# A change to a kernel

A Trainium2 kernel in Tile for eight cores. Each change is traced through the code before it is run; then its result is given, and at the end why.

## The inputs

From the reference program:

~~~python
D_MODEL = 2048
BATCH = 1
SEQ = 512
DEPTH = 1
D_MIX = D_MODEL
D_CONV = D_MIX // 2
CONV_WIDTH = 3
N_HEADS = 8
HEAD_DIM = 128
D_ATTN = N_HEADS * HEAD_DIM
N_KV_HEADS = 2
GQA_GROUP = N_HEADS // N_KV_HEADS
D_KV = N_KV_HEADS * HEAD_DIM
N_BRANCH = 3
CMP_LEN = 32
CMP_STRIDE = 16
CMP_HIDDEN = 256
SLC_LEN = 64
N_SLC = 16
WINDOW = 512
Q_BLOCK = 128
ROPE_THETA = 10000.0
D_FF = 4 * D_MODEL
EPS = 1e-6
FORCE_BONUS = 1e4
D_IN = 3 * D_CONV + D_ATTN + 2 * N_BRANCH * D_KV + N_BRANCH * N_HEADS
kernel_name = "hybrid_shortconv_nsa_adaln_block"
_drawn_inputs = setup_float32
def setup_float32(seed: int = 0) -> dict:
    key = jax.random.key(0)
    ks = jax.random.split(key, 24)
    f32 = jnp.float32
    def nrm(k, shape, s):
        return jax.random.normal(k, shape, f32) * s
    L = DEPTH
    return {
        "x": nrm(ks[0], (BATCH, SEQ, D_MODEL), 1.0),
        "c": nrm(ks[1], (BATCH, D_MODEL), 1.0),
        "w_ada": nrm(ks[2], (L, D_MODEL, 6 * D_MODEL), 0.5 * D_MODEL ** -0.5),
        "b_ada": nrm(ks[3], (L, 6 * D_MODEL), 0.02),
        "norm1_g": 1.0 + nrm(ks[4], (L, D_MODEL), 0.02),
        "w_in": nrm(ks[5], (L, D_MODEL, D_IN), D_MODEL ** -0.5),
        "conv_w": nrm(ks[6], (L, CONV_WIDTH, D_CONV), CONV_WIDTH ** -0.5),
        "conv_b": nrm(ks[7], (L, D_CONV), 0.02),
        "cmp_pe_k": nrm(ks[8], (L, CMP_LEN, HEAD_DIM), 0.1),
        "cmp_pe_v": nrm(ks[9], (L, CMP_LEN, HEAD_DIM), 0.1),
        "cmp_w1_k": nrm(ks[10], (L, CMP_LEN * HEAD_DIM, CMP_HIDDEN), (CMP_LEN * HEAD_DIM) ** -0.5),
        "cmp_w2_k": nrm(ks[11], (L, CMP_HIDDEN, HEAD_DIM), CMP_HIDDEN ** -0.5),
        "cmp_w1_v": nrm(ks[12], (L, CMP_LEN * HEAD_DIM, CMP_HIDDEN), (CMP_LEN * HEAD_DIM) ** -0.5),
        "cmp_w2_v": nrm(ks[13], (L, CMP_HIDDEN, HEAD_DIM), CMP_HIDDEN ** -0.5),
        "gnorm_conv_g": 1.0 + nrm(ks[14], (L, D_CONV), 0.02),
        "gnorm_attn_g": 1.0 + nrm(ks[15], (L, D_ATTN), 0.02),
        "w_out": nrm(ks[16], (L, D_MIX, D_MODEL), D_MIX ** -0.5),
        "norm2_g": 1.0 + nrm(ks[17], (L, D_MODEL), 0.02),
        "w_ff1": nrm(ks[18], (L, D_MODEL, D_FF), D_MODEL ** -0.5),
        "w_ff2": nrm(ks[19], (L, D_FF, D_MODEL), D_FF ** -0.5),
        "normf_g": 1.0 + nrm(ks[20], (D_MODEL,), 0.02),
    }
def setup_float32(seed=0):
    import zlib
    import numpy as np
    out = dict(_drawn_inputs(seed))
    spreads = {}
    factors = {'norm1_g': 7.133,
     'conv_b': 191.53,
     'cmp_pe_k': 8.0,
     'cmp_pe_v': 13.234,
     'gnorm_conv_g': 112.316,
     'gnorm_attn_g': 109.901,
     'norm2_g': 18.091,
     'normf_g': 24.011}
    for name, (base, spread) in spreads.items():
        noise = np.random.default_rng([zlib.crc32(name.encode()), seed]).standard_normal(out[name].shape)
        drawn = base * np.exp(spread * noise) if base else spread * noise
        out[name] = __import__('jax').numpy.asarray(drawn.astype(out[name].dtype))
    for name, factor in factors.items():
        out[name] = (out[name] * factor).astype(out[name].dtype)
    return out
def setup_inputs():
    return {k: jnp.asarray(v).astype(jnp.bfloat16) for k, v in setup_float32(0).items()}
~~~

## The kernel

This version passes the check below. Parts that the changes do not touch are left out, as marked.

~~~python
import numpy as np
import ml_dtypes
import concourse.bass as bass
from concourse import mybir
BF = mybir.dt.bfloat16
F32 = mybir.dt.float32
FP = mybir.dt.float16
ALU = mybir.AluOpType
ACT = mybir.ActivationFunctionType
AX = mybir.AxisListType
EPS = 1e-6
ALL = [list(range(8))]
EIGHT = ("core_a", "core_b", "hbm")
def input_shard_spec():
    return {
        "norm1_g": (None, EIGHT),
        "norm2_g": (None, EIGHT),
        "conv_w": (None, None, EIGHT),
        "conv_b": (None, EIGHT),
        "gnorm_conv_g": (None, EIGHT),
        "gnorm_attn_g": (None, EIGHT),
        "normf_g": (EIGHT,),
# ... lines 23 to 47 left out
def kernel(tc, ins, outs):
    nc = tc.nc
    V, S, G, P, SP = nc.vector, nc.scalar, nc.gpsimd, nc.tensor, nc.sync
    out = outs[0]
    ET = mybir.EngineType
# ... lines 53 to 66 left out
    def spd(after=None, **kw):
        d = SP.dma_start(**kw)
        prev = after or (last[-1] if last else None)
        if prev is not None:
            tc.add_manual_dep(
                d.ins, prev.ins.name,
                mybir.DependencyInfo(mybir.DependencyClass.NoSync, mybir.DependencyReason.SCHED_ONLY),
                reason="issue order",
            )
        last.append(d)
        return d
    def wload(o, i, depth=3):
        ins_ = spd(out=o, in_=i)
        if len(chain) >= depth:
            tc.add_manual_dep(
                ins_.ins,
                chain[-depth].ins.name,
                mybir.DependencyInfo(mybir.DependencyClass.Sync, mybir.DependencyReason.DATA),
                reason="dma depth",
            )
        chain.append(ins_)
        return ins_
    def hold(load, until):
        tc.add_manual_dep(
            load.ins, until.ins.name,
            mybir.DependencyInfo(mybir.DependencyClass.Sync, mybir.DependencyReason.DATA),
            reason="exchange first",
        )
    pending = []
    def fill(ns):
        t = 0
        while pending and t < ns:
            try:
                t += next(pending[0])
            except StopIteration:
                pending.pop(0)
    def drain(gen):
        if gen in pending:
            while pending[0] is not gen:
                fill(1)
            while pending and pending[0] is gen:
                fill(1)
    with (
# ... lines 110 to 112 left out
    ):
        def ps(tag, shape, dt=F32):
            n = {"mm": 2, "s": 3, "t": 2, "o": 1}[tag]
            return PS.tile(shape, dt, tag=tag, bufs=n, name="ps_" + tag)
        ident = K.tile([128, 128], BF, name="ident")
        idf = K.tile([128, 128], F32, name="idf")
        cc = K.tile([128, 2], F32, name="cc")
        mhalf = K.tile([128, 4], F32, name="mhalf")
        ones = K.tile([128, 1], BF, name="ones")
        epsb = K.tile([128, 1], F32, name="epsb")
        wff1 = K.tile([128, 16, 1024], BF, name="wff1")
        vec = K.tile([128, 40], F32, name="vec")
        xo = K.tile([128, 4, 256], BF, name="xo")
        g12 = K.tile([128, 2, 256], BF, name="g12")
        nfB = K.tile([128, 256], F32, name="nfB")
        m2 = K.tile([128, 4], F32, name="m2")
        e1 = K.tile([128, 8, 4], F32, name="e1")
        hb = K.tile([128, 4 * 8 * 259], BF, name="hb")
        hT = hb[:, 0:8192].bitcast(FP).rearrange("p (k t) -> p k t", k=16)
        h2T = hb[:].rearrange("p (c r f) -> p c r f", c=4, r=8)
        h2p = [K.tile([128, 259], BF, name=f"h2p{c}") for c in range(4)]
        x1b = [K.tile([128, 256], BF, name=f"x1b{c}") for c in range(4)]
        g2c = K.tile([128, 2], FP, name="g2c")
        sc = K.tile([128, 16], FP, name="sc")
        jk2 = K.tile([128, 256], BF, name="jk2")
        r2B = K.tile([128, 4, 128], F32, name="r2B")
        r2s = K.tile([128, 2, 2, 2], BF, name="r2s")
# ... lines 140 to 144 left out
        def rsq(o, ss, scale, tmp, eng=V):
            eng.tensor_scalar(out=tmp, in0=ss, scalar1=scale, scalar2=EPS, op0=ALU.mult, op1=ALU.add)
            G.tensor_tensor(out=o, in0=tmp, in1=mhalf[:, 0 : o.shape[-1]], op=ALU.pow)
        with tc.sbuf_pool(name="early", bufs=1) as E, tc.sbuf_pool(name="wk", bufs=2) as W:
            tab = E.tile([128, 1280], FP, name="tab")
            msk = E.tile([128, 256], BF, name="msk")
# ... lines 151 to 154 left out
            ycA = [E.tile([128, 8, 258], BF, name=f"ycA{h}") for h in range(2)]
            yaA = [E.tile([128, 8, 129], BF, name=f"yaA{c}") for c in range(4)]
            wgA = E.tile([128, 8, 48], BF, name="wgA")
            kvA = E.tile([128, 8, 512], FP, name="kvA")
            hidA = E.tile([128, 8, 62], BF, name="hidA")
            gA = E.tile([128, 8, 3], F32, name="gA")
            xnA = E.tile([128, 4, 8, 256], FP, tag="b16", bufs=2, name="xnA")
# ... lines 162 to 169 left out
            def ag(o, i, pat="R p f -> S p R f", a2a=False):
                s = sem.pop(0)
                kw = dict(rearrange=pat) if a2a else dict(repeat=pat)
                inc = cc1.remote_dma_broadcast_einops(o, i, remote_sem=s, **kw)
                cc1.wait_inc(s, inc, acquire=[o])
            crow = E.tile([16, 128], BF, name="crow")
            rows1 = E.tile([15, 128], BF, name="rows1")
            V.memset(rows1[:], 1.0)
            sel = E.tile([15, 4], BF, name="sel")
            rowsP = E.tile([16, 128], BF, name="rowsP")
            rows3 = E.tile([10, 128], BF, name="rows3")
            ada1 = E.tile([128, 16, 2, 256], BF, tag="b16", bufs=2, name="ada")
            xs = E.tile([128, 2, 512], BF, name="xs")
            xnS = E.tile([128, 2, 512], FP, name="xnS")
            pairF = E.tile([128, 128], F32, name="pairF")
# ... lines 185 to 188 left out
            warm = E.tile([128, 4], F32, name="warm")
# ... lines 190 to 196 left out
            def f1load(mp, depth, khs=(0, 1)):
                for kh in khs:
                    wff1_.append(wload(
                        wff1[:, 8 * kh : 8 * kh + 8, 256 * mp : 256 * mp + 256],
                        f1src[:, 8 * kh : 8 * kh + 8, 256 * mp : 256 * mp + 256],
                        depth=depth,
                    ))
# ... lines 204 to 208 left out
            def ada_load(t, js):
                ls_ = []
                for kh in range(2):
                    for n, j in js:
                        w_ = wload(
                            t[:, 8 * kh : 8 * kh + 8, n, :],
                            asrc[:, 8 * kh : 8 * kh + 8, j, bass.ds(pidS * 256, 256)],
                        )
                        ls_.append(w_)
                return ls_
            ada_load(ada1, [(0, 0), (1, 1)])
            wgp = E.tile([128, 2, 24], BF, name="wgp")
# ... lines 221 to 225 left out
            wkv = E.tile([128, 16, 256], BF, tag="w8", bufs=2, name="wkv")
# ... lines 227 to 231 left out
            wqc = [E.tile([128, 16, 128], BF, tag="wqc", bufs=4, name=f"wqc{n}") for n in range(4)]
# ... lines 233 to 237 left out
            def needs(inst, key):
                for d in cond_a[key]:
                    tc.add_manual_dep(
                        inst.ins, d.ins.name,
                        mybir.DependencyInfo(mybir.DependencyClass.Sync, mybir.DependencyReason.DATA),
                        reason="loaded under a condition",
                    )
            def either(key, out_, k_, v_):
                a_ = spd(out=out_, in_=k_, cond=isk)
                b_ = spd(after=last[-2], out=out_, in_=v_, cond=isv)
                cond_a.setdefault(key, []).append(a_)
                tc.declare_no_dep(b_.ins, a_.ins, reason="only one of the two runs")
            spd(out=msk[:], in_=d_msk[:, 0:256])
            either("pe", rowsP[:], ins["cmp_pe_k"][0, :, :], ins["cmp_pe_v"][0, :, :])
            cw1 = E.tile([128, 16, 256], BF, tag="w8", bufs=2, name="cw1")
# ... lines 253 to 276 left out
            cw2 = E.tile([128, 2, 2, 128], BF, name="cw2")
            for n, nm in enumerate(("cmp_w2_k", "cmp_w2_v")):
                spd(out=cw2[:, n, :, :], in_=ins[nm][0, :, :].rearrange("(p t) n -> p t n", p=128))
            ada2 = E.tile([128, 16, 1, 256], BF, tag="b16", bufs=2, name="ada2")
            ada_load(ada2, [(0, 2)])
            wout = E.tile([128, 16, 256], BF, tag="w8", bufs=2, name="wout")
# ... lines 283 to 285 left out
            ada3 = E.tile([128, 16, 2, 256], BF, tag="b16", bufs=2, name="ada3")
# ... lines 287 to 294 left out
            def b_of(j):
                return vec[:, j : j + 7 : 6]
            def gemv(t, pg, ns=(0, 1), lhs=None, start=True):
                lhs = lhs or (lambda kt, n, h: t[:, kt, n, h * 128 : (h + 1) * 128])
                w = pg.shape[-1]
                for kh in range(2):
                    for n in ns:
                        for kt in range(8 * kh, 8 * kh + 8):
                            for h in range(2):
                                P.matmul(
                                    pg[:, 2 * (n - ns[0]) + h, :],
                                    lhsT=lhs(kt, n, h),
                                    rhs=sc[:, kt : kt + 1].to_broadcast([128, w]),
                                    start=(start and kt == 0 and n == ns[0] and h == 0),
                                    stop=(kt == 15 and n == ns[-1] and h == 1),
                                )
                                yield 33
            def steps(g, n=1000):
                for _ in range(n):
                    if next(g, None) is None:
                        return
            jk = E.tile([128, 2, 512], BF, tag="jkz", name="jk")
            sab = E.tile([128, 2], F32, name="sab")
            rr = E.tile([128, 1], F32, name="rr")
            tmp1 = E.tile([128, 1], F32, name="tmp1")
# ... lines 320 to 341 left out
            cT = E.tile([128, 16], F32, name="cT")
            V.tensor_copy(cT[:], pc[:])
            th = E.tile([128, 16], F32, name="th")
# ... lines 345 to 356 left out
            dg = E.tile([128, 128], FP, name="dg")
            V.tensor_scalar(out=dg[:], in0=ident[:], scalar1=rr[:], scalar2=None, op0=ALU.mult)
            for q in range(2):
                pt = ps("mm", [128, 4, 128])
                for k in range(4):
                    P.matmul(
# ... lines 363 to 370 left out
            def xpiece(g):
                ag(xnA[:, g, :, :], xnS[:, g % 2, 256 * (g // 2) : 256 * (g // 2) + 256])
            xpiece(0)
            pv = ps("t", [128, 15], BF)
            P.transpose(pv[:], rows1[:], ident[0:15, 0:15])
            V.tensor_copy(vec[:, 0:14], pv[:, 0:14])
            pg = ps("t", [128, 4, 1])
            e1p = E.tile([128, 4], F32, name="e1p")
            P.matmul(pg[:, :, 0], lhsT=rows1[:], rhs=sel[:], start=True, stop=False)
            steps(gemv(ada1, pg, start=False))
            e1done = V.tensor_tensor(out=e1p[:, 0:2], in0=pg[:, 2:4, 0], in1=vec[:, 12:14], op=ALU.mult)
            V.tensor_copy(e1p[:, 2:4], pg[:, 0:2, 0])
            hold(wkv_[1], e1done)
# ... lines 384 to 400 left out
            ckv = E.tile([128, 512], FP, tag="c1", name="ckv")
            skv = E.tile([128, 512], FP, tag="c2", name="skv")
            V.tensor_scalar(out=ckv[:], in0=cosT, scalar1=cc[:, 0:1], scalar2=cc[:, 1:2], op0=ALU.mult, op1=ALU.add)
            V.tensor_scalar(out=skv[:], in0=sinT, scalar1=cc[:, 0:1], scalar2=None, op0=ALU.mult)
            def projg(w, pm, k0=0, k1=16):
                for kt in range(k0, k1):
                    P.matmul(pm[:], lhsT=w(kt), rhs=hT[:, kt, :], start=(kt == 0), stop=(kt == 15))
                    yield 263
            def rope1(pm, scale):
                u = W.tile([128, 512], FP, name="u")
                S.activation(u[:], pm[:], ACT.Copy, scale=scale)
                return u
            def rope2(u, co, si, dst):
                pr = ps("t", [128, 512])
                P.matmul(pr[:], lhsT=rotM, rhs=u[:], start=True, stop=True)
                a = W.tile([128, 512], FP, bufs=1, name="ra")
                b = W.tile([128, 512], FP, bufs=1, name="rb")
                V.tensor_tensor(out=a[:], in0=u[:], in1=co, op=ALU.mult)
                V.tensor_tensor(out=b[:], in0=pr[:], in1=si, op=ALU.mult)
                return V.tensor_tensor(out=dst, in0=a[:], in1=b[:], op=ALU.add)
            kvS = E.tile([128, 8, 512], FP, name="kvS")
            pm0 = ps("mm", [128, 512])
            pm1 = ps("mm", [128, 512])
            for k in range(4):
                steps(projg(lambda kt: wkv[:, kt, 0:128], pm0, 4 * k, 4 * k + 4))
# ... lines 426 to 432 left out
            u1_ = rope1(pm1, 1.0)
            pmq = ps("mm", [128, 512])
            gq = projg(lambda kt: wqc[0][:, kt, :], pmq)
            steps(gq, 3)
# ... lines 437 to 442 left out
            Gt = E.tile([128, 2, 2, 32], FP, name="Gt")
            G.memset(Gt[:], 0.0)
            kvc = E.tile([128, 3, 512], FP, name="kvc")
# ... lines 446 to 452 left out
            def vec2():
                pv3 = ps("t", [128, 10], BF)
                P.transpose(pv3[:], rows3[:], ident[0:10, 0:10])
                V.tensor_copy(vec[:, 14:24], pv3[:])
            pgt = ps("o", [128, 24])
            for kt in range(16):
# ... lines 459 to 463 left out
            gS = E.tile([128, 8, 3], F32, name="gS")
            S.activation(gS[:].rearrange("p r n -> p (r n)"), pgt[:], ACT.Tanh, scale=0.5)
            ag(gA[:], gS[:], "R p S f -> S p R f", a2a=True)
            hidS = E.tile([128, 8, 62], BF, name="hidS")
            phs = []
            def hid_m(t):
                ph = ps("s", [128, 93])
                for l in range(16):
                    mm = P.matmul(
                        ph[:].rearrange("p (g j) -> p g j", g=3),
                        lhsT=cw1[:, l, t:256:2], rhs=kvc[:, :, l : l + 481 : 16],
                        start=(l == 0), stop=(l == 15),
                    )
                    if t == 0 and l == 0:
                        needs(mm, "cw1")
                phs.append(ph)
            def hid_v(t):
                ph = phs[t]
                pec = E.tile([128, 1], F32, name=f"pec{t}")
                V.tensor_copy(pec[:], ph[:, 62:63])
                for g in range(2):
                    V.tensor_scalar(
                        out=hidS[:, 4 * g : 4 * g + 4, 31 * t : 31 * t + 31],
                        in0=ph[:, 31 * g : 31 * g + 31].unsqueeze(1).to_broadcast([128, 4, 31]),
                        scalar1=pec[:], scalar2=None, op0=ALU.add,
                    )
            hid_m(0)
            qT = E.tile([128, 512], FP, name="qT")
# ... lines 492 to 494 left out
            gate = E.tile([128, 4, 3], F32, name="gate")
            hid_v(1)
            ag(hidA[:], hidS[:], "R p S f -> S p R f", a2a=True)
            ycp = E.tile([128, 2, 258], BF, name="ycp")
            cv = {}
            def conv():
                pm = ps("mm", [128, 512])
                yield from projg(lambda kt: wqc[1][:, kt, :], pm)
                cv["uc"] = E.tile([128, 512], BF, tag="c1", name="ucs")
                S.copy(cv["uc"][:], pm[:])
                pm = ps("mm", [128, 512])
                yield from projg(lambda kt: wqc[2][:, kt, :], pm)
                cv["h"] = pm
                pm = ps("mm", [128, 512])
                yield from projg(lambda kt: wqc[3][:, kt, :], pm)
                cv["b"] = pm
            def conv1():
                vpad = E.tile([128, 514], BF, tag="c2", name="vpad")
                G.memset(vpad[:, 0:2], 0.0)
                V.tensor_tensor(out=vpad[:, 2:514], in0=cv["h"][:], in1=cv["uc"][:], op=ALU.mult)
                z = E.tile([128, 512], F32, tag="jkz", name="z")
                S.activation(z[:], vpad[:, 2:514], ACT.Identity, bias=vec[:, 19:20], scale=vec[:, 18:19])
                cv["z"], cv["v"] = z, vpad
            def conv2():
                z, vpad = cv["z"], cv["v"]
                for k in (1, 0):
                    V.scalar_tensor_tensor(
                        out=z[:], in0=vpad[:, k : k + 512], scalar=vec[:, 16 + k : 17 + k], in1=z[:],
                        op0=ALU.mult, op1=ALU.add,
                    )
            def conv3():
                z = cv["z"]
                V.tensor_tensor(out=z[:], in0=cv["b"][:], in1=z[:], op=ALU.mult)
                ysq = E.tile([128, 512], BF, tag="c1", name="ysq")
                S.activation(ysq[:], z[:], ACT.Square)
                V.tensor_scalar(
                    out=ycp[:, :, 0:256], in0=z[:].rearrange("p (h t) -> p h t", h=2), scalar1=vec[:, 20:21],
                    scalar2=None, op0=ALU.mult,
                )
                conv.ysq = ysq
            def conv_end():
                pq = ps("t", [128, 4])
                for c in range(4):
                    P.matmul(
                        pq[:, c : c + 1], lhsT=conv.ysq[:, c * 128 : (c + 1) * 128], rhs=ones[:],
                        start=True, stop=True,
                    )
                V.tensor_copy(ycp[:, :, 256:258], pq[:].rearrange("p (h c) -> p h c", h=2))
                for h in range(2):
                    ag(ycA[h][:], ycp[:, h, :])
            gcol = E.tile([128, 6], FP, name="gcol")
            def mod_g(n, tag):
                pg = ps(tag, [128, 2, 32])
                yield from gemv(ada2, pg, (n,))
                V.tensor_tensor(
                    out=gcol[:, 2 * n : 2 * n + 2], in0=pg[:, :, 0], in1=b_of(2 if n == 0 else 5), op=ALU.add
                )
            def bcast(n, dst, tag="t"):
                pb = ps(tag, [128, 256])
                for h in range(2):
                    P.matmul(
                        pb[:, h * 128 : (h + 1) * 128],
                        lhsT=gcol[:, 2 * n + h : 2 * n + h + 1].to_broadcast([128, 128]), rhs=identF,
                        start=True, stop=True,
                    )
                S.copy(dst, pb[:])
            def fold1(kh):
                V.tensor_tensor(
                    out=wout[:, 4 * kh : 4 * kh + 4, :], in0=wout[:, 4 * kh : 4 * kh + 4, :],
                    in1=g12[:, 0:1, :].to_broadcast([128, 4, 256]), op=ALU.mult,
                )
            def mod_n2():
                pg = ps("s", [128, 4, 32])
                yield from gemv(ada3, pg)
                V.tensor_tensor(out=m2[:, 2:4], in0=pg[:, 0:2, 0], in1=b_of(3), op=ALU.add)
                t2 = E.tile([128, 2], F32, name="t2")
                V.tensor_tensor(out=t2[:], in0=pg[:, 2:4, 0], in1=b_of(4), op=ALU.add)
                V.scalar_tensor_tensor(
                    out=m2[:, 0:2], in0=t2[:], scalar=1.0, in1=vec[:, 14:16], op0=ALU.add, op1=ALU.mult
                )
                S.copy(h2p[0][:, 128:258:129], m2[:, 2:4])
            g_conv, g_g1, g_n2 = conv(), mod_g(0, "o"), mod_n2()
            pending += [g_conv]
            kcT = E.tile([128, 32], FP, name="kcT")
            vcm = E.tile([32, 128], FP, name="vcm")
            def gelu():
                hx = E.tile([128, 2, 62], F32, name="hx")
                ha = E.tile([128, 2, 62], F32, name="ha")
                V.tensor_tensor(out=hx[:], in0=hidA[:, 0:4:2, :], in1=hidA[:, 1:4:2, :], op=ALU.add)
                V.tensor_tensor(out=ha[:], in0=hx[:], in1=hx[:], op=ALU.mult)
                V.scalar_tensor_tensor(
                    out=ha[:], in0=ha[:], scalar=1.0 / 0.044715, in1=hx[:], op0=ALU.add, op1=ALU.mult
                )
                S.activation(ha[:], ha[:], ACT.Tanh, scale=0.7978845608028654 * 0.044715)
                return hx, ha
            def gelu2(hx, ha):
                V.scalar_tensor_tensor(
                    out=Gt[:, :, :, 0:31], in0=ha[:].rearrange("p k (t j) -> p k t j", t=2), scalar=1.0,
                    in1=hx[:].rearrange("p k (t j) -> p k t j", t=2), op0=ALU.add, op1=ALU.mult,
                )
            def cmp2():
                pk = ps("s", [128, 2, 128])
                for t in range(2):
                    P.matmul(
                        pk[:, 0, 0:32], lhsT=cw2[:, 0, t, :], rhs=Gt[:, 0, t, :], start=(t == 0), stop=(t == 1)
                    )
                for t in range(2):
                    P.matmul(
                        pk[0:32, 1, :], lhsT=Gt[:, 1, t, :], rhs=cw2[:, 1, t, :], start=(t == 0), stop=(t == 1)
                    )
                S.activation(kcT[:], pk[:, 0, 0:32], ACT.Copy, scale=0.5)
                S.activation(vcm[:], pk[0:32, 1, :], ACT.Copy, scale=0.5)
            kT = {1: kvA[:, 4, :], 2: kvA[:, 6, :]}
            vN = {}
            for b, sl in ((1, 5), (2, 7)):
                vN[b] = E.tile([128, 4, 128], FP, name=f"vN{b}")
            def vtrans():
                for b, sl in ((1, 5), (2, 7)):
                    pt = ps("t", [128, 4, 128], FP)
                    for kb in range(4):
                        P.transpose(pt[:, kb, :], kvA[:, sl, kb * 128 : (kb + 1) * 128], identF)
                    S.copy(vN[b][:], pt[:])
            def busy(n):
                pw = ps("mm", [128, 512])
                for _ in range(n):
                    P.matmul(pw[:], lhsT=identF, rhs=tab[:, 0:512], start=True, stop=True)
            st = [dict() for _ in range(4)]
            ptc = E.tile([32, 4, 128], BF, name="ptc")
            def a_s(c):
                a_s1(c)
                a_s2(c)
            def a_s1(c):
                n = (c + 1) * 128
                d = st[c]
                qc = qT[:, c * 128 : (c + 1) * 128]
                d["nm"] = W.tile([128, 2], F32, name="nm")
                d["rs"] = W.tile([128, 2], F32, name="rs")
                d["p"], d["sp"] = {}, {}
                for b in (1, 2):
                    sp = ps("s", [128, n])
                    if n > 128:
                        P.matmul(sp[:, 0 : n - 128], lhsT=qc, rhs=kT[b][:, 0 : n - 128], start=True, stop=True)
                    P.matmul(sp[:, n - 128 : n], lhsT=qc, rhs=kT[b][:, n - 128 : n], start=True, stop=False)
                    P.matmul(sp[:, n - 128 : n], lhsT=ident[:], rhs=causal, start=False, stop=True)
                    d["sp"][b] = sp
            def a_s2(c):
                n = (c + 1) * 128
                d = st[c]
                for b in (1, 2):
                    sp = d["sp"][b]
                    V.tensor_reduce(out=d["nm"][:, b - 1 : b], in_=sp[:], axis=AX.X, op=ALU.max, negate=True)
                    pb = W.tile([128, n], BF, tag=f"pb{b}", name=f"pb{b}")
                    S.activation(
                        pb[:], sp[:], ACT.Exp, bias=d["nm"][:, b - 1 : b], accum_out=d["rs"][:, b - 1 : b]
                    )
                    d["p"][b] = pb
            def a_d(c):
                d = st[c]
                V.reciprocal(d["rs"][:], d["rs"][:])
                V.tensor_tensor(out=d["rs"][:], in0=d["rs"][:], in1=gate[:, c, 1:3], op=ALU.mult)
                d["dg"] = {}
                for b in (1, 2):
                    dg = W.tile([128, 128], BF, tag="dgw", bufs=4, name="dgw")
                    V.tensor_scalar(
                        out=dg[:], in0=ident[:], scalar1=d["rs"][:, b - 1 : b], scalar2=None, op0=ALU.mult
                    )
                    d["dg"][b] = dg
            def a_t(c):
                d = st[c]
                d["pt"] = {}
                for b in (1, 2):
                    pt = ps("t", [128, (c + 1) * 128])
                    for kb in range(c + 1):
                        P.matmul(
                            pt[:, kb * 128 : (kb + 1) * 128], lhsT=d["p"][b][:, kb * 128 : (kb + 1) * 128],
                            rhs=d["dg"][b][:], start=True, stop=True,
                        )
                    pts = E.tile([128, (c + 1) * 128], BF, name=f"pts{c}{b}")
                    if b == 1:
                        V.tensor_copy(pts[:], pt[:])
                    else:
                        S.copy(pts[:], pt[:])
                    d["pt"][b] = pts
            cm = {}
            def x_s():
                sp = ps("s", [128, 4, 32])
                for c in range(4):
                    P.matmul(
                        sp[:, c, :], lhsT=qT[:, c * 128 : (c + 1) * 128], rhs=kcT[:], start=True, stop=False
                    )
                    P.matmul(sp[:, c, :], lhsT=ident[:], rhs=cmpb[:, c, :], start=False, stop=True)
                nm = E.tile([128, 4], F32, name="nmc")
                rs = E.tile([128, 4], F32, name="rsc")
                V.tensor_reduce(out=nm[:], in_=sp[:], axis=AX.X, op=ALU.max, negate=True)
                pc_ = E.tile([128, 4, 32], BF, name="pcmp")
                for c in range(4):
                    S.activation(
                        pc_[:, c, :], sp[:, c, :], ACT.Exp, bias=nm[:, c : c + 1], accum_out=rs[:, c : c + 1]
                    )
                cm["p"], cm["rs"] = pc_, rs
            def x_d():
                rs = cm["rs"]
                V.reciprocal(rs[:], rs[:])
                V.tensor_tensor(out=rs[:], in0=rs[:], in1=gate[:, :, 0], op=ALU.mult)
                cm["dg"] = []
                for c in range(4):
                    dg = W.tile([128, 128], BF, tag="dgc", bufs=4, name="dgc")
                    V.tensor_scalar(out=dg[:], in0=ident[:], scalar1=rs[:, c : c + 1], scalar2=None, op0=ALU.mult)
                    cm["dg"].append(dg)
            def x_t():
                pt = ps("t", [32, 4, 128])
                for c in range(4):
                    P.matmul(pt[:, c, :], lhsT=cm["p"][:, c, :], rhs=cm["dg"][c][:], start=True, stop=True)
                S.copy(ptc[:], pt[:])
            def a_o(c):
                d = st[c]
                po = ps("mm" if c == 2 else "s", [128, 128])
                P.matmul(po[:], lhsT=vcm[:], rhs=ptc[:, c, :], start=True, stop=False)
                for b in (1, 2):
                    for kb in range(c + 1):
                        P.matmul(
                            po[:], lhsT=vN[b][:, kb, :], rhs=d["pt"][b][:, kb * 128 : (kb + 1) * 128],
                            start=False, stop=(b == 2 and kb == c),
                        )
                d["yap"] = W.tile([128, 129], BF, bufs=4, name="yap")
                d["sq"] = W.tile([128, 128], BF, bufs=4, name="sq")
                S.activation(d["sq"][:], po[:], ACT.Square)
                S.activation(d["yap"][:, 0:128], po[:], ACT.Copy, scale=vec[:, 21:22])
            def a_q(c):
                d = st[c]
                pq = ps("o", [128, 1])
                P.matmul(pq[:], lhsT=d["sq"][:], rhs=ones[:], start=True, stop=True)
                cp = V.tensor_copy(d["yap"][:, 128:129], pq[:])
                if c == 1:
                    hold(xo_, cp)
                ag(yaA[c][:], d["yap"][:])
            rc = E.tile([128, 4], F32, name="rc")
            sc4 = E.tile([128, 4], F32, name="sc4")
            tc4 = E.tile([128, 4], F32, name="tc4")
            ra = E.tile([128, 4], F32, name="ra1")
            sa4 = E.tile([128, 4], F32, name="sa4")
            ta4 = E.tile([128, 4], F32, name="ta4")
            def ra_of(c):
                for k in (c, c + 1):
                    V.tensor_reduce(
                        out=sa4[:, k : k + 1], in_=yaA[k][:, :, 128:129].rearrange("p r c -> p c r"),
                        axis=AX.X, op=ALU.add,
                    )
                rsq(ra[:, c : c + 2], sa4[:, c : c + 2], 1.0 / 1024, ta4[:, c : c + 2])
            def rc_of(h):
                k = slice(2 * h, 2 * h + 2)
                rd = V.tensor_reduce(
                    out=sc4[:, k], in_=ycA[h][:, :, 256:258].rearrange("p r c -> p c r"), axis=AX.X, op=ALU.add
                )
                if h == 0:
                    hold(wff1_[0], rd)
                rsq(rc[:, k], sc4[:, k], 1.0 / 1024, tc4[:, k])
            def gates():
                V.tensor_scalar(
                    out=gate[:], in0=gA[:, 0:8:2, :], scalar1=0.5, scalar2=0.5, op0=ALU.mult, op1=ALU.add,
                )
                vm = E.tile([128, 1], F32, name="vm")
                V.tensor_scalar(out=vm[:], in0=cmpb[:, 0, 0:1], scalar1=0.0, scalar2=None, op0=ALU.is_ge)
                V.tensor_tensor(out=gate[:, 0, 0:1], in0=gate[:, 0, 0:1], in1=vm[:], op=ALU.mult)
            fill(1000)
            vtrans()
            a_s(0)
            fill(1000)
            a_s(1)
            gates()
            fill(1900)
            a_d(0)
            a_t(0)
            ge = gelu()
            fill(1300)
            vec2()
            fill(300)
            a_d(1)
            gelu2(*ge)
            a_s(2)
            fill(1300)
            a_t(1)
            cmp2()
            fill(1300)
            conv1()
            x_s()
            a_d(2)
            fill(1300)
            a_t(2)
            a_s(3)
            fill(1300)
            x_d()
            a_d(3)
            steps(g_g1)
            x_t()
            conv2()
            fill(1600)
            a_t(3)
            drain(g_conv)
            bcast(0, g12[:, 0, :], "mm")
            a_o(0)
            a_o(1)
            conv3()
            steps(g_n2, 8)
            a_q(0)
            fold1(2)
            a_o(2)
            steps(g_n2, 8)
            a_q(1)
            fold1(3)
            steps(g_n2, 8)
            conv_end()
            steps(g_n2, 6)
            a_q(2)
            fold1(0)
            a_o(3)
            steps(g_n2, 16)
            fold1(1)
            def r2_of(hf, eng=V):
                s2 = K.tile([128, 2], F32, name=f"s2{hf}")
                r2 = K.tile([128, 2], F32, name=f"r2{hf}")
                part = h2T[:, 2 * hf : 2 * hf + 2, :, 258]
                if eng is V:
                    V.tensor_reduce(out=s2[:], in_=part, axis=AX.X, op=ALU.add)
                else:
                    s8 = K.tile([128, 2, 4], F32, name="s8")
                    eng.tensor_tensor(out=s8[:], in0=part[:, :, 0:4], in1=part[:, :, 4:8], op=ALU.add)
                    eng.tensor_tensor(out=s8[:, :, 0:2], in0=s8[:, :, 0:2], in1=s8[:, :, 2:4], op=ALU.add)
                    eng.tensor_tensor(out=s2[:], in0=s8[:, :, 0], in1=s8[:, :, 1], op=ALU.add)
                rsq(r2[:], s2[:], 1.0 / 2048, s2[:], eng)
                return r2
            def r2_bc(hf, r2):
                hi, lo = r2s[:, hf, 0, :], r2s[:, hf, 1, :]
                V.tensor_copy(hi, r2[:])
                V.tensor_tensor(out=lo, in0=r2[:], in1=hi, op=ALU.subtract)
                pr = ps("t", [128, 2, 128])
                for c in range(2):
                    for n, part in enumerate((hi, lo)):
                        P.matmul(
                            pr[:, c, :], lhsT=part[:, c : c + 1].to_broadcast([128, 128]), rhs=ident[:],
                            start=(n == 0), stop=(n == 1),
                        )
                S.copy(r2B[:, 2 * hf : 2 * hf + 2, :], pr[:])
            def o_a(c, mid=None):
                pw = ps("mm", [128, 256])
                for R in range(8):
                    if mid and R == 6:
                        mid()
                    P.matmul(
                        pw[:], lhsT=yaA[c][:, R, 0:128], rhs=wout[:, 8 + R, :],
                        start=(R == 0), stop=(R == 7),
                    )
                st[c]["pw"] = pw
            def o_u(c):
                u1 = W.tile([128, 256], F32, bufs=4, name="u1")
                V.scalar_tensor_tensor(
                    out=u1[:], in0=st[c]["pw"][:], scalar=ra[:, c : c + 1], in1=xo[:, c, :],
                    op0=ALU.mult, op1=ALU.add,
                )
                st[c]["u1"] = u1
            def o_c(c, mid=None):
                d = st[c]
                pw = ps("s", [128, 256])
                for R in range(8):
                    if mid and R == 7:
                        mid()
                    P.matmul(
                        pw[:], lhsT=ycA[c // 2][:, R, c % 2 * 128 : c % 2 * 128 + 128], rhs=wout[:, R, :],
                        start=(R == 0), stop=(R == 7),
                    )
                d["pc"] = pw
            def o_s(c):
                d = st[c]
                x1_ = V.scalar_tensor_tensor(
                    out=x1b[c][:], in0=d["pc"][:], scalar=rc[:, c : c + 1], in1=d["u1"][:], op0=ALU.mult, op1=ALU.add
                )
                if c == 1:
                    hold(wff1_[1], x1_)
                with nc.allow_low_precision(reason="partial sum of squares travels as bf16"):
                    S.activation(jk2[:], x1b[c][:], ACT.Square, accum_out=h2p[c][:, 258:259])
            def o_t(c):
                px = ps("t", [128, 2, 128], BF)
                for h in range(2):
                    P.transpose(px[:, h, :], x1b[c][:, h * 128 : (h + 1) * 128], ident[:])
                st[c]["px"] = px
            def o_h(c):
                px = st[c]["px"]
                for h in range(2):
                    V.tensor_scalar(
                        out=h2p[c][:, 129 * h : 129 * h + 128], in0=px[:, h, :], scalar1=m2[:, h : h + 1],
                        scalar2=None, op0=ALU.mult,
                    )
                ag(h2T[:, c, :, :], h2p[c][:])
            def f1(hf, m, pf=None, k0=0, k1=16):
                w = 129 if hf == 0 else 128
                pf = pf or ps("mm", [128, 2, w])
                for kt in range(k0, k1):
                    R, h = kt // 2, kt % 2
                    P.matmul(
                        pf[:], lhsT=wff1[:, kt, m * 128 : (m + 1) * 128],
                        rhs=h2T[:, 2 * hf : 2 * hf + 2, R, 129 * h : 129 * h + w],
                        start=(kt == 0), stop=(kt == 15),
                    )
                return pf
            o_a(0, lambda: a_q(3))
            o_a(1)
            V.tensor_copy(gcol[:, 4:6], vec[:, 22:24])
            ra_of(0)
            o_u(0)
            o_u(1)
            rc_of(0)
            steps(g_n2)
            bcast(2, nfB[:], "mm")
            o_c(0)
            o_s(0)
            o_c(1, lambda: o_t(0))
            o_s(1)
            o_h(0)
            o_a(2, lambda: o_t(1))
            o_h(1)
            ra_of(2)
            rc_of(1)
            o_u(2)
            o_a(3)
            o_u(3)
            o_c(2)
            o_s(2)
            o_c(3)
            o_s(3)
            o_t(2)
            o_h(2)
            pf00 = ps("s", [128, 2, 129])
            pf01 = ps("s", [128, 2, 129])
            for c in range(2):
                for kt in range(16):
                    for m, pf in enumerate((pf00, pf01)):
                        P.matmul(
                            pf[:, c, :], lhsT=wff1[:, kt, m * 128 : (m + 1) * 128],
                            rhs=h2T[:, c, kt // 2, 129 * (kt % 2) : 129 * (kt % 2) + 129],
                            start=(c + kt == 0), stop=(c + kt == 16),
                        )
                if c == 0:
                    r2a = r2_of(0)
                    o_t(3)
                    o_h(3)
                    r2_bc(0, r2a)
            r2b = r2_of(1, G)
            ctx1.__exit__(None, None, None)
        with tc.sbuf_pool(name="late", bufs=1) as L, tc.sbuf_pool(name="wk2", bufs=2) as W:
            ada4 = [W.tile([128, 4, 256], BF, tag="fo", bufs=4, name="ada4") for _ in range(4)]
            wff2 = L.tile([128, 64, 256], BF, name="wff2")
            f2src = ins["w_ff2"][0, :, :].rearrange("(k p) n -> p k n", p=128)
            wff2_ = []
            for q in range(8):
                w_ = wload(wff2[:, 8 * q : 8 * q + 8, :], f2src[:, 8 * q : 8 * q + 8, :], 20 if q > 4 else 3)
                wff2_.append(w_)
            ada4_ = [
                wload(ada4[k][:], asrc[:, 4 * k : 4 * k + 4, 5, bass.ds(pidS * 256, 256)], 20) for k in range(4)
            ]
            aT = [L.tile([128, 8, 8, 256], BF, name=f"aT{h}") for h in range(2)]
            fA = [L.tile([128, 8, 257], BF, name=f"fA{c}") for c in range(3)]
            fH = [L.tile([128, 8, 128], BF, name=f"fH{h}") for h in range(2)]
            ssl = L.tile([128, 2], F32, name="ssl")
            sA = L.tile([128, 8, 2], F32, name="sA")
            shw = L.tile([128, 8], F32, name="shw")
            with tc.collective(
                replica_groups=ALL, shared_outs=[t[:] for t in aT] + [t[:] for t in fA] + [t[:] for t in fH] + [sA[:]], sems=14
            ) as cc1:
                sem = list(cc1.sems)
                def ag2(o, i, pat):
                    s = sem.pop(0)
                    inc = cc1.remote_dma_broadcast_einops(o, i, remote_sem=s, repeat=pat)
                    cc1.wait_inc(s, inc, acquire=[o])
                def f1e(hf, m, pf, dst):
                    if hf == 0:
                        V.tensor_copy(shw[:, m : m + 1], pf[:, 0, 128:129])
                    t = W.tile([128, 2, 128], F32, name="t")
                    V.tensor_tensor(
                        out=t[:], in0=pf[:, :, 0:128], in1=r2B[:, 2 * hf : 2 * hf + 2, :], op=ALU.mult
                    )
                    rl = W.tile([128, 256], F32, name="rl")
                    S.activation(rl[:], t[:].rearrange("p a b -> p (a b)"), ACT.Relu, bias=shw[:, m : m + 1])
                    return V.tensor_tensor(out=dst, in0=rl[:], in1=rl[:], op=ALU.mult)
                def g2_a():
                    pg = ps("o", [128, 2, 1])
                    steps(gemv(None, pg, (0,), lambda kt, n, h: ada4[kt // 4][:, kt % 4, h * 128 : (h + 1) * 128]))
                    V.tensor_tensor(out=g2c[:], in0=pg[:, :, 0], in1=b_of(5), op=ALU.add)
                def g2_b():
                    pb = ps("o", [128, 256])
                    for h in range(2):
                        P.matmul(
                            pb[:, h * 128 : (h + 1) * 128],
                            lhsT=g2c[:, h : h + 1].to_broadcast([128, 128]), rhs=ident[:],
                            start=True, stop=True,
                        )
                    S.copy(g12[:, 1, :], pb[:])
                for hf in range(2):
                    for mp in range(4):
                        ap_ = W.tile([128, 2, 256], BF, tag="ap", bufs=8, name="ap")
                        for m in range(2):
                            if hf + mp == 0:
                                pf = (pf00, pf01)[m]
                            else:
                                pf = f1(hf, 2 * mp + m)
                            if hf == 0 and mp == 3 and m == 1:
                                r2_bc(1, r2b)
                            ev = f1e(hf, 2 * mp + m, pf, ap_[:, m, :])
                        if (hf, mp) == (0, 3):
                            hold(wff2_[5], ev)
                        ag2(
                            aT[hf][:, :, 2 * mp : 2 * mp + 2, :].rearrange("p r m t -> p r (m t)"),
                            ap_[:].rearrange("p m t -> p (m t)"), "R p f -> S p R f",
                        )
                def ff2(c, lo, n, rhs=None):
                    hf, off = c // 2, (c % 2) * 128
                    pf = ps("mm", [128, n])
                    order = [(R, m) for R in range(8) for m in range(8)]
                    if c == 2:
                        order.sort(key=lambda i: i[1])
                    if rhs:
                        P.matmul(pf[:], lhsT=ident[:], rhs=x1b[c][:, lo : lo + n], start=True, stop=False)
                    for R, m in order:
                        if c == 1 and (R, m) == (1, 0):
                            g2_a()
                        if c == 1 and (R, m) == (2, 0):
                            g2_b()
                        P.matmul(
                            pf[:], lhsT=aT[hf][:, R, m, off : off + 128],
                            rhs=rhs(R, m) if rhs else wff2[:, 8 * R + m, lo : lo + n],
                            start=(R + m == 0 and not rhs), stop=(R + m == 14),
                        )
                    return pf
                def scaled(R):
                    V.tensor_tensor(
                        out=aT[0][:, R, :, 0:128], in0=wff2[:, 8 * R : 8 * R + 8, 128:256],
                        in1=g12[:, 1:2, 128:256].to_broadcast([128, 8, 128]), op=ALU.mult,
                    )
                def resid(c, pf, lo, n, fp, ss):
                    tt = W.tile([128, n], F32, name=f"tt{n}")
                    V.tensor_tensor(out=tt[:], in0=pf[:], in1=g12[:, 1, lo : lo + n], op=ALU.mult)
                    V.tensor_tensor(out=tt[:], in0=tt[:], in1=x1b[c][:, lo : lo + n], op=ALU.add)
                    jk3 = W.tile([128, n], BF, name=f"jk3{n}")
                    with nc.allow_low_precision(reason="partial sum of squares travels as bf16"):
                        S.activation(jk3[:], tt[:], ACT.Square, accum_out=ss)
                    V.tensor_tensor(out=fp, in0=tt[:], in1=nfB[:, lo : lo + n], op=ALU.mult)
                def rfac(src):
                    sf = W.tile([128, 1], F32, name="sf")
                    rf = W.tile([128, 1], F32, name="rf")
                    V.tensor_reduce(out=sf[:], in_=src, axis=AX.XY, op=ALU.add)
                    S.activation(sf[:], sf[:], ACT.Sqrt, bias=epsb[:], scale=1.0 / 2048)
                    V.reciprocal(rf[:], sf[:])
                    return rf
                def store(c, q, fo):
                    return (SP, S)[q].dma_start(
                        out=out[0, c * 128 : (c + 1) * 128, 1024 * q : 1024 * q + 1024],
                        in_=fo.rearrange("p r f -> p (r f)"),
                    )
                def send(c, pf):
                    fp = W.tile([128, 257], BF, name="fp")
                    resid(c, pf, 0, 256, fp[:, 0:256], fp[:, 256:257])
                    ag2(fA[c][:], fp[:], "R p f -> S p R f")
                def final(c):
                    rf = rfac(fA[c][:, :, 256:257])
                    fos = []
                    for q in range(2):
                        fo = W.tile([128, 4, 256], BF, tag="fo", bufs=4, name="fo")
                        V.tensor_scalar(
                            out=fo[:], in0=fA[c][:, 4 * q : 4 * q + 4, 0:256], scalar1=rf[:], scalar2=None,
                            op0=ALU.mult,
                        )
                        fos.append(fo)
                    return fos
                def stores(c, fos):
                    return [store(c, q, fos[q][:]) for q in range(2)]
                fps = W.tile([128, 2, 128], BF, name="fps")
                fol = W.tile([128, 8, 256], BF, bufs=1, name="fol")
                pf0 = ff2(0, 0, 256)
                pf1 = ff2(1, 0, 256)
                send(0, pf0)
                send(1, pf1)
                for R in range(2):
                    scaled(R)
                stores(0, final(0))
                stores(1, final(1))
                for R in range(2, 8):
                    scaled(R)
                send(2, ff2(2, 0, 256))
                pf = ff2(3, 0, 128)
                stores(2, final(2))
                resid(3, pf, 0, 128, fps[:, 0, :], ssl[:, 0:1])
                ag2(fH[0][:], fps[:, 0, :], "R p f -> S p R f")
                pf = ff2(3, 128, 128, lambda R, m: aT[0][:, R, m, 0:128])
                jk3 = W.tile([128, 128], BF, name="jk3128")
                S.activation(jk3[:], pf[:], ACT.Square, accum_out=ssl[:, 1:2])
                V.tensor_tensor(out=fps[:, 1, :], in0=pf[:], in1=nfB[:, 128:256], op=ALU.mult)
                ag2(sA[:], ssl[:], "R p f -> S p R f")
                ag2(fH[1][:], fps[:, 1, :], "R p f -> S p R f")
                rf = rfac(sA[:])
                def fin(h, q0, q1, eng=V):
                    o_, i_ = fol[:, q0:q1, 128 * h : 128 * h + 128], fH[h][:, q0:q1, :]
                    if eng is S:
                        S.activation(o_, i_, ACT.Copy, scale=rf[:])
                    else:
                        V.tensor_scalar(out=o_, in0=i_, scalar1=rf[:], scalar2=None, op0=ALU.mult)
                fin(0, 0, 2)
                fin(1, 0, 2)
                fin(0, 2, 8, S)
                fin(1, 2, 8)
                for eng, q0, q1 in ((SP, 0, 2), (SP, 2, 8)):
                    eng.dma_start(
                        out=out[0, 384:512, 256 * q0 : 256 * q1], in_=fol[:, q0:q1, :].rearrange("p r f -> p (r f)")
                    )
~~~

## The check

Each version is built for the chip and then run in the instruction-level simulator with its race detector on. The run must end, and the outputs must be finite and agree with the reference within bounds. A version can fail by a data race, a semaphore race, a deadlock, NaN or inf, wrong values, a read of memory that it has not written, or a refusal by the build. The simulator fills memory that was never written with NaN and refuses most reads of bytes that still belong to an earlier tile. Tile gives a tile its slot at its first write; tiles of one tag take their slots in the order in which the code first writes them, while other ready work may be reordered; a deadlock over slots is found when the kernel is built. The race detector takes semaphore waits and drains, with what follows from them, as order. Queue order serves between TensorE's matmuls and transposes, except in the row-tile case below; on another engine it does not order a compute instruction's write after an earlier compute instruction's read, whatever the distance. It also counts as data races, when nothing orders them, two engines on one PSUM bank and 32-partition quadrant, reads included; two matmuls from different row tiles of one tiling mode into one bank and quadrant; and two Pool instructions in which different Q7 cores both read or both write the same 16 partitions, the cores being counted from each operand's start partition. A wait on an engine's compute instruction covers its earlier compute instructions. Most reads of SBUF or PSUM bytes last written under another tensor's name are refused, padding included.

## Change 1, to the kernel above

~~~diff
--- before.py
+++ after.py
@@ -791,6 +791,7 @@
             fill(1600)
             a_t(3)
             drain(g_conv)
+            V.tensor_copy(gcol[:, 4:6], vec[:, 22:24])
             bcast(0, g12[:, 0, :], "mm")
             a_o(0)
             a_o(1)
@@ -896,15 +897,14 @@
                         start=(kt == 0), stop=(kt == 15),
                     )
                 return pf
+            bcast(2, nfB[:], "t")
             o_a(0, lambda: a_q(3))
             o_a(1)
-            V.tensor_copy(gcol[:, 4:6], vec[:, 22:24])
             ra_of(0)
             o_u(0)
             o_u(1)
             rc_of(0)
             steps(g_n2)
-            bcast(2, nfB[:], "mm")
             o_c(0)
             o_s(0)
             o_c(1, lambda: o_t(0))
@@ -927,6 +927,8 @@
             pf01 = ps("s", [128, 2, 129])
             for c in range(2):
                 for kt in range(16):
+                    if c == 1 and kt == 12:
+                        r2_bc(0, r2a)
                     for m, pf in enumerate((pf00, pf01)):
                         P.matmul(
                             pf[:, c, :], lhsT=wff1[:, kt, m * 128 : (m + 1) * 128],
@@ -937,7 +939,6 @@
                     r2a = r2_of(0)
                     o_t(3)
                     o_h(3)
-                    r2_bc(0, r2a)
             r2b = r2_of(1, G)
             ctx1.__exit__(None, None, None)
         with tc.sbuf_pool(name="late", bufs=1) as L, tc.sbuf_pool(name="wk2", bufs=2) as W:
~~~

### Trace

1. The diff, hunk by hunk.
 - Hunk 1 adds `V.tensor_copy(gcol[:, 4:6], vec[:, 22:24])` after `drain(g_conv)`, ahead of `bcast(0, ...)`. SBUF only.
 - Hunk 2 adds `bcast(2, nfB[:], "t")` ahead of `o_a(0)`, and removes the later copy and `bcast(2, nfB[:], "mm")`. It touches `gcol`, `nfB` and PSUM tags `t` (2 slots) and `mm` (2 slots).
 - Hunk 3 puts `r2_bc(0, r2a)` at `c == 1 and kt == 12`, inside the `pf00`/`pf01` accumulation. It touches `r2s`, `r2B` and one `t` slot.
 - Hunk 4 removes the call from the end of the `c == 0` trip.

2. Hunk 1: are `vec[:, 22:24]` written by then? `vec2()` runs `V.tensor_copy(vec[:, 14:24], pv3[:])`, and the main sequence calls it before `a_d(1)`, well ahead of `drain(g_conv)`. No later printed line writes those columns. `gcol[:, 0:2]` is written by `mod_g(0, "o")`; `steps(g_g1)` allows 1000 steps against 2·8·2 = 32 yields, so its closing add is issued. Columns 4:6 are disjoint from 0:2. Both operands are SBUF, and the fp32-to-fp16 copy is the same instruction as before.

3. Hunk 2, operands. `bcast(2, ...)` reads `gcol[:, 4:6]`, because 2n+h gives 4 and 5, and hunk 1 writes them earlier in the code. Did the old position after `steps(g_n2)` matter? `mod_n2` writes `m2`, `t2` and `h2p[0][:, 128:258:129]`, never `gcol` or `nfB`. `nfB` has its first printed read in `resid`, in the late pool. It has a single printed writer, the ScalarE copy in `bcast`.

4. Hunk 2, slots of `t`. The order of first writes is: `a_t(3)` b=1, `a_t(3)` b=2, `pq` of `conv_end`, the new `pb`, then `px` of `o_t(0)`. With two slots, `pb` follows `a_t(3)` b=2, freed by `S.copy(pts[:], pt[:])`. `px` 0 follows `pq`, freed by the copy into `ycp[:, :, 256:258]`. `px` 1 follows `pb`, freed by `S.copy(nfB)`. Each release comes earlier in the code than its taker and depends on nothing later. The size is 256 fp32 = 1 KiB, within a bank.

5. Hunk 2, slots of `mm`. The order is now `bcast(0)`, `a_o(2)`, `o_a(0)`, `o_a(1)`, `o_a(2)`, `o_a(3)`. `o_a(2)` reuses the bank of `o_a(0)`, released by `o_u(0)`; `o_a(3)` reuses that of `o_a(1)`, released by `o_u(1)`. Both calls stand before `o_a(2)`. Removing the bcast shifts the parity by one, and no open tile is waited on by its own reader.

6. Does the early bcast disturb the half-done `g_n2` group? That group's `pg` is on tag `s`, a different bank. The Trainium skill's PSUM page says a `first_mm` clears bits only in its own bank and written quadrants. Inside `pb`, h=1's start clears the bits of h=0's finished columns but not their data. That group is complete, so nothing is lost.

7. Hunk 3: can matmuls into `pr` break `pf00`/`pf01`? Those two hold `s` slots while `pr` holds a `t` slot, so the banks differ. At c=1, kt=12 the groups have received 16+12 products each. The next has `start=(c + kt == 0)` = (13 == 0), false, so it accumulates. Stop is at c=1, kt=15, sum 16. `pr[:, 0]` ends with n=1 before `pr[:, 1]` starts with n=0, so the start does not cut an open sum.

8. Hunk 3, names and slots. `r2a` is bound in the c=0 trip, before c=1. `c`, `n` and `part` in `r2_bc` are function locals, so the outer `c` is unchanged. The `t` order `px` 2, `px` 3, `pr` is as before: `pr` takes the slot of `px` 2, released by `o_h(2)`.

9. Could the wait for `r2a` close a cycle? `pr` needs `hi` and `lo`, those need the Pool `pow`, and that needs the tensor_reduce over `h2T[:, 0:2, :, 258]`. That data comes from `o_h(0)` and `o_h(1)` on every core, both issued before the loop. The c=1 matmuls already need the same c=1 data. `o_h(3)` precedes the new call, so no core withholds a send that another needs. `pf00` is first read in the late pool, hence TensorE waits on no reader of it here.

10. Hunk 4: who first reads `r2B[:, 0:2]`? It is `f1e(0, 0, ...)` in the late section, after the loop. `r2_bc(1, r2b)` writes `r2B[:, 2:4]` and `r2s[:, 1]`, disjoint halves. `r2_of(1, G)` uses `s8`, `s21` and `r21`, none shared with the moved block. The `ag` calls keep their order, so `sem.pop(0)` hands out the same semaphores.

11. Weighing: no fault was found. Arithmetic is unchanged; only positions and one bank tag move. The riskiest new access is the `pr` group inside the open `pf00`/`pf01` sums, closed by the separate tags and by `start=(c + kt == 0)`. The hidden lines defining `identF` and the pools are not touched. The forecast is a pass.

Verdict before the run: it passes the check (chance of passing: 93 in 100).

### Result

The version passed the check.

## Why change 1 passed

A near version read memory that it had not written, or went out of bounds:

~~~text
concourse.bass_interp.WorkerFailure: Worker process crashed during simulation: 1 (exit code 1), 2 (exit code 1), 3 (exit code 1), 4 (exit code 1), 6 (exit code 1), 7 (exit code 1), 8 (exit code 1)
Worker 1 raised RuntimeError: Attempt to read data for sbuf tensor gcol_555 (id: 96) accessed memory that's uninitialized
(The other workers' errors are in this exception's `raised`, and on stderr.)
~~~

From that version to this one:

~~~diff
--- before.py
+++ after.py
@@ -792,4 +792,5 @@
             a_t(3)
             drain(g_conv)
+            V.tensor_copy(gcol[:, 4:6], vec[:, 22:24])
             bcast(0, g12[:, 0, :], "mm")
             a_o(0)
@@ -900,5 +901,4 @@
             o_a(0, lambda: a_q(3))
             o_a(1)
-            V.tensor_copy(gcol[:, 4:6], vec[:, 22:24])
             ra_of(0)
             o_u(0)
~~~

The place most easily broken is the second `bcast`. `bcast(2, nfB[:], "t")` now stands ahead of `o_a(0, lambda: a_q(3))`. With n = 2 its `lhsT=gcol[:, 2 * n + h : 2 * n + h + 1]` reads columns 4 and 5 of `gcol`. `mod_g(0, "o")` writes only columns 0 and 1. The only printed writer of 4 and 5 is `V.tensor_copy(gcol[:, 4:6], vec[:, 22:24])`. This version puts it after `drain(g_conv)`, before that read in code order, and `vec2()` has already filled `vec[:, 14:24]`.

The near version left that copy after `o_a(1)`, behind the `bcast`. Its message, "Attempt to read data for sbuf tensor gcol_555", reports uninitialized memory. It names the tensor but not the reading instruction; the printed code reads columns 4 and 5 only in the matmuls of that `bcast`. The two differing hunks are the copy added early and the copy taken out late.

The rule comes from the message and the check: a matmul's read must follow a write of those bytes, and Tile derives its waits from the order in which the code issues the accesses, so a later write cannot serve an earlier read.

The moved `r2_bc(0, r2a)` is safe too: `pr` is on tag `t`, `pf00` and `pf01` on `s`, and at c = 1, kt = 12 `start=(c + kt == 0)` is false.

The trace in hindsight. The forecast was right. Step 3 decided it: `gcol[:, 4:6]` is read by the moved `bcast` and "hunk 1 writes them earlier in the code", which is exactly the point where the near version failed. Step 11 ranked the open `pf00`/`pf01` sums as riskiest; the near run points to `gcol` instead. Recounted and correct: 32 yields for `g_g1`, 16 + 12 products at kt = 12, `mm` and `t` slot orders, stop at 1 + 15. Step 11 leaves `identF` and the pools to left-out lines; the pass settles those for the simulator only, and this version was not run on a chip.

To carry over. When a read is moved ahead of other work, find the writer of exactly the columns it reads, computed from its index expression, and check that this writer still stands before it in code order; a neighbouring slice of the same tile being written does not help.
